# A change to a kernel

A Trainium2 kernel in raw Bass. Each change is traced through the code before it is run; then its result is given, and at the end why.

## The inputs

From the reference program:

~~~python
D_MODEL = 2048
BATCH = 1
SEQ = 256
DEPTH = 2
GRID_W = 64
CTX_LEN = 256
N_MIXERS = 2
EPS = 1e-6
GLA_HEADS = 4
GLA_KEY_DIM = D_MODEL // 2
GLA_VAL_DIM = D_MODEL
GLA_DK = GLA_KEY_DIM // GLA_HEADS
GLA_DV = GLA_VAL_DIM // GLA_HEADS
GLA_GATE_RANK = 16
GLA_GATE_NORM = 16.0
GLA_CHUNK = 64
GLA_IN_DIM = 2 * GLA_KEY_DIM + 2 * GLA_VAL_DIM
DIFF_HEAD_DIM = 128
DIFF_HEADS = D_MODEL // (2 * DIFF_HEAD_DIM)
DIFF_VAL_DIM = 2 * DIFF_HEAD_DIM
DIFF_WIDTH = DIFF_HEADS * DIFF_VAL_DIM
DIFF_IN_DIM = 4 * DIFF_WIDTH
Q_BLOCK = 128
ROPE_BASE = 10000.0
kernel_name = "hybrid_gla_diffattn_prefix_dit"
_drawn_inputs = setup_inputs
def setup_inputs(seed: int = 0) -> dict:
    key = jax.random.key(seed)
    ks = jax.random.split(key, 24)
    n_a = (DEPTH + N_MIXERS - 1) // N_MIXERS
    n_b = DEPTH // N_MIXERS
    nrm = jax.random.normal
    f32 = jnp.float32
    D = D_MODEL
    return {
        "x": nrm(ks[0], (BATCH, SEQ, D), f32),
        "c": nrm(ks[1], (BATCH, D), f32),
        "ctx": nrm(ks[2], (BATCH, CTX_LEN, D), f32),
        "c_ctx": nrm(ks[3], (D,), f32),
        "norm_w": 1.0 + 0.02 * nrm(ks[4], (DEPTH, D), f32),
        "ada_w": nrm(ks[5], (DEPTH, D, 3 * D), f32) * D ** -0.5,
        "ada_b": 0.02 * nrm(ks[6], (DEPTH, 3 * D), f32),
        "gla_w_in": nrm(ks[7], (n_a, D, GLA_IN_DIM), f32) * D ** -0.5,
        "gla_gate_a1": nrm(ks[8], (n_a, 2, D, GLA_GATE_RANK), f32) * D ** -0.5,
        "gla_gate_a2": nrm(ks[9], (n_a, 2, GLA_GATE_RANK, GLA_KEY_DIM), f32) * GLA_GATE_RANK ** -0.5,
        "gla_gate_b": 0.1 * nrm(ks[10], (n_a, 2, GLA_KEY_DIM), f32),
        "gla_gn_w": 1.0 + 0.02 * nrm(ks[11], (n_a, GLA_DV), f32),
        "gla_w_out": nrm(ks[12], (n_a, GLA_VAL_DIM, D), f32) * GLA_VAL_DIM ** -0.5,
        "diff_w_in": nrm(ks[13], (n_b, D, DIFF_IN_DIM), f32) * D ** -0.5,
        "diff_qn_w": 1.0 + 0.02 * nrm(ks[14], (n_b, 2, DIFF_HEAD_DIM), f32),
        "diff_kn_w": 1.0 + 0.02 * nrm(ks[15], (n_b, 2, DIFF_HEAD_DIM), f32),
        "diff_lam": 0.1 * nrm(ks[16], (n_b, 4, DIFF_HEAD_DIM), f32),
        "diff_subln_w": 1.0 + 0.02 * nrm(ks[17], (n_b, DIFF_VAL_DIM), f32),
        "diff_w_out": nrm(ks[18], (n_b, DIFF_WIDTH, D), f32) * DIFF_WIDTH ** -0.5,
    }
def setup_inputs(seed=0):
    import zlib
    import numpy as np
    out = dict(_drawn_inputs(seed))
    spreads = {}
    factors = {'norm_w': 3.164,
     'gla_gn_w': 5.721,
     'diff_qn_w': 8.0,
     'diff_kn_w': 8.0,
     'diff_subln_w': 8.0}
    for name, (base, spread) in spreads.items():
        noise = np.random.default_rng([zlib.crc32(name.encode()), seed]).standard_normal(out[name].shape)
        drawn = base * np.exp(spread * noise) if base else spread * noise
        out[name] = __import__('jax').numpy.asarray(drawn.astype(out[name].dtype))
    for name, factor in factors.items():
        out[name] = (out[name] * factor).astype(out[name].dtype)
    return out
~~~

## The kernel

This version passes the check below. Parts that the changes do not touch are left out, as marked.

~~~python
import math
from contextlib import ExitStack
import numpy as np
import concourse.bass as bass
from concourse import mybir
F32 = mybir.dt.float32
F32R = mybir.dt.float32r
I32 = mybir.dt.int32
ACT = mybir.ActivationFunctionType
ALU = mybir.AluOpType
AX = mybir.AxisListType
P = 128
D = 2048
NT = 4
TOK = NT * P
X0, X1, C0, C1 = range(NT)
NK = D // P
CW = 512
PAIRS = NK // 2
RING = 4
EPS = 1e-6
GRID_W = 64
ROPE_BASE = 10000.0
G_HEADS, G_DK, G_DV, G_RANK = 4, 256, 512, 16
# ... lines 25 to 33 left out
HALF_COLS = D // 2
HALVES = 8
WEIGHS = HALVES * NK
GATE0, SHIFT1, SCALE1, GATE1 = range(4)
def weigh_places():
    at_ = []
    for h in range(G_HEADS):
        c = 3 * h
        if h > 0:
            at_ += [(c, 5, 1 if h < 3 else 2), (c, 6, 1), (c, 7, 1), (c + 1, 0, 1), (c + 1, 1, 1)]
        at_ += [(c + 1, 3, 1), (c + 1, 7, 2), (c + 2, 0, 1), (c + 2, 1, 1), (c + 2, 3, 1)]
        if h < G_HEADS - 1:
            at_ += [(c + 2, 6, 2 if h < 2 else 1), (c + 3, 0, 1)]
            at_ += [(c + 3, 1, 1)] if h < 2 else []
            at_ += [(c + 3, 3, 3)]
        if h == 0:
            at_ += [(c + 3, 4, 2), (c + 3, 5, 1)]
    at_ += [(OUT0, 3, 4), (OUT0, 5, 2), (OUT0, 6, 1), (OUT0, 7, 2), (OUT0 + 1, 0, 1), (OUT0 + 1, 1, 1)]
    for c in (OUT0 + 1, OUT0 + 2):
        at_ += [(c, 3, 1), (c, 4, 2), (c, 5, 2), (c, 6, 2), (c, 7, 2), (c + 1, 0, 1), (c + 1, 1, 1)]
    at_ += [(OUT0 + 3, 3, 1), (OUT0 + 3, 4, 2), (OUT0 + 3, 5, 1)]
    for h in range(1, A_HEADS - 1):
        c = DIFF + 2 * h
        at_ += [(c, 1, 1), (c, 7, 2), (c + 1, 0, 2), (c + 1, 1, 1)]
    return at_
def weigh_table():
    table = []
    for c, p, n in weigh_places():
        at_ = c * PAIRS + p
        for _ in range(n):
            m = len(table)
            if m < WEIGHS and not (m and m % NK == 0 and at_ < table[-1] + 2) and (m < 6 * NK or c > DIFF):
                table.append(at_)
    assert len(table) == WEIGHS and table[6 * NK - 1] <= (OUT0 + 3) * PAIRS + 6
    return table
WEIGH_AT = weigh_table()
SUM_AT = [WEIGH_AT[NK * i + NK - 1] - 2 for i in range(HALVES)]
SUM_OUT = [n + 4 for n in SUM_AT]
COLUMNS_AT = {SUM_AT[3] + 4: 1, SUM_AT[5] + 2: 2}
# ... lines 73 to 75 left out
GROUPS = ((0, 4, 0, 8), (4, 4, 8, 16), (8, 4, 16, 24), (12, 2, 24, 28), (14, 2, 28, 32))
# ... lines 77 to 86 left out
def quad_landed(n):
    slot, _ = startup_slot(n)
    return 16 * sum(8 // GROUPS[group_of(m)][1] for m in range(n + 1) if startup_slot(m)[0] == slot)
# ... lines 90 to 92 left out
def landed(c, p):
    return 16 * (2 * sum(pieces(i) for i in range(c)) + pieces(c) * (p // RING + 1))
# ... lines 95 to 106 left out
    return DIFF + h + 1 + h // 2
BANKS1 = DIFF + 3 * A_HEADS // 2
V_C, V_CCTX, V_NORM, V_GATEB, V_GN, V_LAM, V_SUB, V_ROWS = 0, 16, 32, 64, 80, 84, 88, 90
class Steps:
    def __init__(self, eng, sem):
        self.eng, self.sem, self.n = eng, sem, 0
    def step(self, ins):
        ins.then_inc(self.sem, 1)
        self.n += 1
    def wait(self):
        self.eng.wait_ge(self.sem, self.n)
def build(nc, io, out):
    with ExitStack() as ctx:
        def sb(name, shape, dt=F32):
            return ctx.enter_context(nc.sbuf_tensor(name, shape, dt))
        def sem(name):
            return ctx.enter_context(nc.semaphore(name))
        hi = sb("acts_hi", [P, NK, TOK], F32R)
        lo = sb("acts_lo", [P, NK, TOK], F32R)
        w_hi = sb("w_hi", [P, RING, 2, CW], F32R)
        w_lo = sb("w_lo", [P, RING, 2, CW], F32R)
        a1 = sb("a1", [P, NK + 1, 2, 2, G_RANK], F32R)
        raw = sb("w_raw", [P, RING, 2, CW])
        ada_w = sb("ada_w", [P, 2, 4, CW])
        ada_rows = sb("ada_rows", [P, CW])
        gate_sums = sb("gate_sums", [P, CW])
        u_at = -(-nc.sbuf_base // 32) * 32
        u = sb("u", [P, NT, D])
        work_at = -(-nc.sbuf_base // 32) * 32
        work = sb("work", [P, 10752])
        ident = sb("ident_sb", [P, P])
        ones = sb("ones", [P, P])
# ... lines 139 to 146 stand in the diff
        sel = sb("sel_sb", [P, 12 + 33])
        mod = sb("mod", [P, 4, NK, 2])
        d1m = sb("d1m", [P, NT, P])
        d2m = sb("d2m", [P, NT, P])
        g_tot = sb("g_tot", [P, NT])
        stat = sb("stat", [P, 4, 8])
        x1_sq = sb("x1_sq", [P, NT, 4])
        smx = sb("softmax_stat", [P, 4, 4])
        lam = sb("lam", [P, 8])
        def view(at, *shape):
            n = int(np.prod(shape))
            v = work[:, at:at + n]
            if len(shape) == 1:
                return v
            names = "abcd"[:len(shape)]
            kw = {names[i]: shape[i] for i in range(1, len(shape))}
            return v.rearrange(f"p ({' '.join(names)}) -> p {' '.join(names)}", **kw)
        xT = view(0, NK, TOK)
        a1_raw = work[0:2 * NK, NT * D:NT * D + P * G_RANK].rearrange("e (p r) -> e p r", r=G_RANK)
        raw_quads = raw[:].rearrange("p r j n -> p (r j) n")
        u_quads = u[:].rearrange("p t (j n) -> p t j n", n=CW)
        quad_slot = [ada_w[:, 0], ada_w[:, 1], raw_quads[:, 4:8]] + [u_quads[:, t] for t in range(NT)]
        quad_slot.append(raw_quads[:, 0:4])
        vec1 = view(10240, P)
        vec2 = view(10368, P)
        lam_pr = view(10496, 2)
        qkT = view(0, 4, TOK)
        v_sb = view(2048, NT, CW)
        bcum = view(4096, 4, TOK)
        silu_g = view(4096, NT, CW)
        t0 = 6144
        ln_t = view(t0, 4, TOK)
        qh = view(t0, TOK)
        kb = view(t0 + 512, TOK)
        q2 = view(t0 + 1024, TOK)
        k2 = view(t0 + 1536, TOK)
# ... lines 183 to 193 left out
        x1T = view(0, NK, TOK)
        gate_row = view(NK * TOK, 2, CW)
# ... lines 196 to 200 left out
        kT_hi = nc.alloc_sbuf_tensor_at("kT_hi", [P, 2, TOK], F32R, offset=work_at + 4 * 5888)
        qT_hi = nc.alloc_sbuf_tensor_at("qT_hi", [P, 2, 2 * P], F32R, offset=work_at + 4 * 6912)
        kT_lo = a1[:].rearrange("p k d a r -> p (k d a r)")[:, 0:2 * TOK].rearrange("p (m t) -> p m t", m=2)
# ... lines 204 to 220 left out
        bank = [ctx.enter_context(nc.psum_tensor(f"bank{i}", [P, CW], F32)) for i in range(8)]
        def x1_bank(k):
            return bank[(4, 5, 6, 4)[k % 4] if k < 12 else (4, 5, 7, 4)[k % 4]]
        vec_in, const_in, a1_in, a2_in = (sem(n) for n in ("vec_in", "const_in", "a1_in", "a2_in"))
# ... lines 225 to 240 left out
        half_sum, half_out = sem("half_sum"), sem("half_out")
# ... lines 242 to 257 left out
        def moved(k):
            if k in ACT_TILES:
                return xT_act, ACT_TILES.index(k) + 1
            return xT_dve, k + 1 - sum(i < k for i in ACT_TILES)
# ... lines 262 to 265 left out
        a1_hi_ok, a1_ok, z_ok, zT_ok = (sem(n) for n in ("a1_hi_ok", "a1_ok", "z_ok", "zT_ok"))
        logit_ok = sem("logit_ok")
        logit_out = sem("logit_out")
# ... lines 269 to 277 left out
        u_ok = sem("u_ok")
# ... lines 279 to 305 left out
        def _(sp):
# ... lines 307 to 309 left out
            def startup_quad(n):
# ... lines 311 to 313 left out
                elif 7 <= n < 11:
                    sp.wait_ge(xt_ok, NK)
                elif 11 <= n < 13:
                    sp.wait_ge(ada_used, n - 6)
                elif n >= 13:
                    sp.wait_ge(ada_used, n - 5)
                first, count, begin, _ = GROUPS[group_of(n)]
                i, cols = n - begin, slice(first * P, (first + count) * P)
# ... lines 322 to 325 left out
            def modulation_tile(m):
# ... lines 327 to 332 left out
                first = part * D + i % 2 * HALF_COLS
                sp.dma_start(ada_tile[:, m % 2], io["ada_w"][layer][k * P:(k + 1) * P, first:first + HALF_COLS])\
# ... lines 335 to 352 left out
            def load_pair(c, p, parts):
                moves = parts(p)
                sp.wait_ge(w_split, c * PAIRS + (p + 1))
                for dst, src in moves:
                    sp.dma_start(dst, src).then_inc(raw_in[p % RING], 16)
            def side_by_side(w, first, second):
                n = CW // 2
                def parts(p):
                    slot = raw[:, p % RING]
                    return [(slot[:, :, n:CW], w[:, 2 * p:2 * p + 2, bass.ds(second, n)]),
                            (slot[:, :, 0:n], w[:, 2 * p:2 * p + 2, bass.ds(first, n)])]
                return parts
            def one_range(w, first):
                def parts(p):
                    return [(raw[:, p % RING], w[:, 2 * p:2 * p + 2, bass.ds(first, CW)])]
                return parts
            def load_chunk(c, parts, following):
                for p in range(PAIRS):
                    if p < RING:
                        if c > 0:
                            load_pair(c, p + RING, parts)
                    elif following is not None:
                        load_pair(c + 1, p - RING, following)
                    for m in range(WEIGHS):
                        if c * PAIRS + p == (6 if m < 2 else WEIGH_AT[m - 2]):
                            modulation_tile(m)
            wg = io["gla_w_in"][0].rearrange("(k p) n -> p k n", p=P)
            wo = io["gla_w_out"][0].rearrange("(k p) n -> p k n", p=P)
            wd = io["diff_w_in"][0].rearrange("(k p) n -> p k n", p=P)
            w1 = io["diff_w_out"][0].rearrange("(k p) n -> p k n", p=P)
            key0, val0, gate0 = 1024, 2048, 4096
            def q_and_k(h):
                return side_by_side(wg, h * G_DK, h * G_DK + key0)
            def gla_head(h, following):
                if h > 0:
                    sp.wait_ge(logit_ok, h * 4)
# ... lines 389 to 396 stand in the diff
                v, g = one_range(wg, h * G_DV + val0), one_range(wg, h * G_DV + gate0)
                load_chunk(c, q_and_k(h), v)
                load_chunk(c + 1, v, g)
                load_chunk(c + 2, g, following)
            def out0(j, following):
                load_chunk(j + OUT0, one_range(wo, j * CW), following)
            def k_and_v(h):
                return side_by_side(wd, h * A_DV + D, h * A_DV + 2 * D)
            def attention_head(h, following):
                c = h * 2 + DIFF
                q_and_g = side_by_side(wd, h * A_DV, h * A_DV + 3 * D)
                load_chunk(c, k_and_v(h), q_and_g)
                load_chunk(c + 1, q_and_g, following)
            def first_chunk(g):
                first, count, begin, end = GROUPS[g]
                split_at = end if count == 2 else end - 1 if g == 0 else end - 2
                for n in range(begin, split_at):
                    startup_quad(n)
                if g < 2:
                    sp.wait_ge(ada_used, 4 if g == 0 else 7)
                load_pair(0, first // 2, q_and_k(0))
                if count == 4:
                    for n in range(split_at, end):
                        startup_quad(n)
                    load_pair(0, first // 2 + 1, q_and_k(0))
            for g in range(STARTS):
                first_chunk(g)
            gla_head(0, q_and_k(1))
            for h in range(1, G_HEADS - 1):
                gla_head(h, q_and_k(h + 1))
            gla_head(G_HEADS - 1, one_range(wo, 0))
            for j in range(0, 3):
# ... lines 429 to 434 left out
            def out1(i):
                def parts(p):
                    j, kp = out1_pair(i * PAIRS + p)
# ... lines 438 to 451 left out
        def _(act):
# ... lines 453 to 455 left out
            def split(c, p):
                act.wait_ge(raw_in[p % RING], landed(c, p))
                act.wait_ge(pair_done, c * PAIRS + (p + 1))
                act.activation(w_hi[:, p % RING], raw[:, p % RING], ACT.Copy).then_inc(w_hi_ok, 1)
                for i in BY_ACT:
                    if SUM_OUT[i] == c * PAIRS + p:
# ... lines 462 to 486 left out
            act.dma_start(work[0:2 * NK, NT * D:NT * D + P * G_RANK],
# ... lines 488 to 494 left out
            def group_rows(g):
# ... lines 496 to 499 left out
                act.activation(ada_rows[:, 0:count * P], bank[6 + g % 2][:, 0:count * P], ACT.Copy).then_inc(row_ok, 1)
            def first_highs(g):
                first, count, _, _ = GROUPS[g]
                for k in range(first, first + count):
                    act.wait_ge(hf_ok, k + 1)
                    act.activation(hi[:, k, :], xT[:, k], ACT.Copy).then_inc(hi_ok, 1)
            def half_rows(i):
# ... lines 507 to 509 left out
                act.activation(ada_rows[:], bank[7][:], ACT.Copy).then_inc(half_out, 1)
            rsqrt(1, NT)
            for k in ACT_TILES:
                act.wait_ge(xt_ok, k + 1)
                act.activation(xT[:, k], bank[k % 6][:], ACT.Copy).then_inc(xT_act, 1)
# ... lines 515 to 517 left out
            act.activation(a1[:, NK].rearrange("p d a r -> p (d a r)"), ones[:, 0:4 * G_RANK], ACT.Copy)
            act.activation(a1[:, 0:NK, :, 0],
                           bank[5][:].rearrange("p (r d k) -> p k d r", r=G_RANK, d=2), ACT.Copy).then_inc(a1_hi_ok, 1)
            for g, (first, count, _, _) in enumerate(GROUPS):
                if count == 4:
                    split(0, first // 2)
                group_rows(g)
                first_highs(g)
                split(0, (first + count) // 2 - 1)
            def decays(h, n):
                b = bcum[:, n, :]
                act.wait_ge(d_ok, h * 4 + (n + 1))
                st.step(act.activation(k2, q2, ACT.Exp, scale=-1.0 / G_NORM))
                act.activation(qh, b, ACT.Exp, scale=1.0 / G_NORM)
                act.activation(kb, kb, ACT.Exp, scale=-1.0 / G_NORM)
                act.activation(q1, q1, ACT.Exp, scale=1.0 / G_NORM)
                act.activation(k1, k1, ACT.Exp, scale=-1.0 / G_NORM)
                last = 0 if n < 2 else P - 1
                act.activation(g_tot[:], b.rearrange("p (t s) -> p t s", s=P)[:, :, last], ACT.Exp,
                               scale=1.0 / G_NORM)
                st.wait()
                act.activation(q2, q2, ACT.Exp, scale=1.0 / G_NORM).then_inc(e_ok, 1)
            def head_columns_out(h):
                for i in range(4):
                    act.wait_ge(ut0_t, 4 * h + i + 1)
                    act.activation(uT0[:, h, i], bank[4 + i % 3][:], ACT.Copy,
                                   scale=cols1[:, V_GN + i:V_GN + i + 1]).then_inc(uT0_ok, 1)
            def high_out0(p):
                for k in (2 * p, 2 * p + 1):
                    act.wait_ge(uT0_ok, k + 1)
                    act.wait_ge(pair_done, (OUT0 - 1) * PAIRS + (p + 1 + RING))
                    act.activation(hi[:, k, :], uT0[:, k // 4, k % 4], ACT.Copy).then_inc(hi_ok, 1)
            def high_last(i):
                act.wait_ge(ut0_t, 12 + i + 1)
                act.activation(hi[:, 12 + i, :], bank[4 + i % 3][:], ACT.Copy,
                               scale=cols1[:, V_GN + i:V_GN + i + 1]).then_inc(hi_ok, 1)
            def gla_head(h, first):
                c = h * 3
                if not first:
                    splits(c, range(4, 8))
                splits(c + 1, range(0, 1))
# ... lines 559 to 564 stand in the diff
                    st.wait()
                    st.step(act.activation(ln_t[:, n], ln_t[:, n], ACT.Exp, scale=-1.0))
                    st.wait()
                    act.activation(ln_t[:, n], ln_t[:, n], ACT.Ln, bias=1.0).then_inc(ln_ok, 1)
                splits(c + 1, range(4, 6))
                decays(h, 0)
                splits(c + 1, range(6, 8))
                splits(c + 2, range(0, 2))
                decays(h, 1)
                splits(c + 2, range(2, 3))
                for t in range(NT):
                    if t == NT - 1:
                        act.wait_ge(pair_done, c * PAIRS + (2 * PAIRS + RING))
                    else:
                        act.wait_ge(acc_ok, h * 9 + (3 + t + 1))
                    act.activation(v_sb[:, t], bank[t][:], ACT.Copy).then_inc(freed[t], 1)
                splits(c + 2, range(3, 5))
                decays(h, 2)
                for t in range(NT):
                    act.wait_ge(freed[t], c + 2)
                act.activation(v_hi, v_sb, ACT.Copy).then_inc(v_hi_ok, 1)
                for p in range(5, 8):
                    split(c + 2, p)
                    if h == G_HEADS - 1:
                        high_out0(p - 5)
                decays(h, 3)
                for p in range(0, 4):
                    if p == 3:
                        for b in range(3):
                            act.wait_ge(at_ok, 3 * h + b + 1)
                            act.activation(at_hi[:, b], at[:, b], ACT.Copy).then_inc(at_hi_ok, 1)
                    split(c + 3, p)
                    if h == G_HEADS - 1 and p < 3:
                        high_out0(p + 3)
                for t in range(NT):
                    if t == NT - 1:
                        act.wait_ge(pair_done, c * PAIRS + (3 * PAIRS + RING))
# ... lines 602 to 620 left out
            def gates_out(layer, conds):
                for cond in range(conds):
                    for j in range(4):
                        row = sum_row(j, cond)
                        act.dma_start(gate_dram[layer, cond:cond + 1, j * CW:(j + 1) * CW], gate_sums[row:row + 1, :])\
# ... lines 626 to 634 left out
            act.wait_ge(half_out, 2)
# ... lines 636 to 648 left out
            def x1_columns_out(ks):
                for k in ks:
                    act.wait_ge(x1t_t, k + 1)
                    act.activation(x1T[:, k], x1_bank(k)[:], ACT.Copy).then_inc(x1T_ok, 1)
            def high1(k):
                act.wait_ge(x1s_ok, k + 1)
                for m in range(2):
                    x = slice(m * 2 * P, (m + 1) * 2 * P)
                    last = act.activation(hi[:, k, x], x1T[:, k, x], ACT.Identity, bias=mod[:, 2, k, m:m + 1])
# ... lines 658 to 675 left out
            for k in range(NK):
# ... lines 677 to 679 left out
                elif k == 4:
# ... lines 681 to 683 left out
            def softmax(h, parts=range(4)):
                for i in parts:
                    act.wait_ge(max_ok, h * 4 + (i + 1))
                    act.activation(probs[:, i // 2, i % 2], bank[4 + i][:], ACT.Exp, bias=smx[:, 0, i:i + 1],
                                   scale=A_D ** -0.5, accum_out=smx[:, 1, i:i + 1]).then_inc(p_ok, 1)
            BATCH = G_HEADS + 2
            def keys_high(h):
                for m in range(2):
                    act.wait_ge(kt_t, h * 2 + (m + 1))
                    act.activation(kT_hi[:, m], bank[4 + m][:], ACT.Copy).then_inc(kT_hi_ok, 1)
            def queries_high(h):
                act.wait_ge(qt_t, h + 1)
                act.activation(qT_hi[:].rearrange("p m n -> p (m n)"), bank[6][:], ACT.Copy).then_inc(qT_hi_ok, 1)
            def high_out1(p):
                for k in (2 * p, 2 * p + 1):
                    if p < 7:
                        act.wait_ge(u1T_ok, p + 1)
                        act.wait_ge(pair_done, (OUT1 - 1) * PAIRS + (p + 1 + RING))
                    else:
                        act.wait_ge(u1T_ok, A_HEADS)
                    act.activation(hi[:, k, 0:2 * P], uT1[:, k], ACT.Copy).then_inc(hi_ok, 1)
# ... lines 705 to 741 left out
            for h in range(1, A_HEADS):
                attention_head(h, True)
                if h == A_HEADS - 2:
                    act.wait_ge(half_out, HALVES)
# ... lines 746 to 778 left out
        def _(pe):
            def startup_quads(from_, to):
                for n in range(from_, to):
# ... lines 782 to 788 left out
                    elif i == 0 and g >= 2:
                        pe.wait_ge(ada_taken, g - 1)
                    quad = quad_slot[slot] if count == 4 else quad_slot[slot].rearrange("p j (a n) -> p (j a) n", a=2)
                    for k in range(per):
                        for m in range(2):
                            row = 32 * (2 * (k % 2) + m)
                            last = pe.matmul(bank[6 + g % 2][row:row + 32, 0:count * P], silu_p[:, per * i + k, :],
# ... lines 796 to 804 left out
            def half_sums(i):
                pe.wait_ge(weighed, NK * (i + 1))
                pe.wait_ge(half_out, i)
                pe.wait_ge(u_ok, NT * min(SUM_AT[i] // PAIRS // 3, G_HEADS))
# ... lines 809 to 812 left out
                for m in range(2 if i < 2 * GATE1 else 1):
                    for b in range(2):
                        row = 32 * (2 * m + b)
                        last = pe.matmul(bank[7][row:row + 32, :], sel[:, 13 - i % 2:45 - i % 2],
# ... lines 817 to 819 left out
            def column_sum(sums):
                pe.wait_ge(half_out, 2 * sums + 2)
                pe.wait_ge(u_ok, NT * G_HEADS)
# ... lines 823 to 826 left out
            def background(c, p):
                at_ = c * PAIRS + p
                for i in range(HALVES):
                    if SUM_AT[i] == at_:
                        half_sums(i)
                if at_ in COLUMNS_AT:
                    column_sum(COLUMNS_AT[at_])
            ALL = tuple((t, t) for t in range(NT))
            def project_pair(c, p, tiles, rows_stationary, frees=None, acts=None, halves=range(2)):
                pe.wait_ge(w_split, c * PAIRS + (p + 1 + RING))
                for j in halves:
# ... lines 838 to 840 left out
                    for t, b in tiles:
                        if k == 0 and frees is not None:
                            pe.wait_ge(freed[b], frees(b))
                        x = slice(t * P, (t + 1) * P)
# ... lines 845 to 855 left out
            def project(c, frees, rows_stationary, tiles=ALL, acts=None, after=None):
                for p in range(PAIRS):
# ... lines 858 to 867 left out
                pe.matmul(bank[7][:, 0:2], ones[:], lam_pr, start=True, stop=True).then_inc(lam_t, 1)
            def inverse_rms_row():
                pe.wait_ge(rs_diag, 1)
                pe.wait_ge(*moved(10))
                pe.matmul(bank[4][:], ones[:], ada_rows[:], start=True, stop=True).then_inc(rs_row_t, 1)
            def row_transposes(k0):
                for k in range(k0, k0 + 4):
                    if k > 5:
                        pe.wait_ge(*moved(k - 6))
                    for t in range(NT):
                        last = pe.transpose(bank[k % 6][:, t * P:(t + 1) * P], u[:, t, k * P:(k + 1) * P], ident[:])
                    last.then_inc(xt_ok, 1)
            def gate_weight_transposes():
                pe.wait_ge(a1_in, 16)
                pe.wait_ge(*moved(11))
                for r in range(G_RANK):
                    last = pe.transpose(bank[5][:, r * 2 * NK:(r + 1) * 2 * NK], a1_raw[:, :, r],
                                        ident[0:2 * NK, 0:2 * NK])
                last.then_inc(a1_t, 1)
            def first_pair(p, halves=range(2)):
                if p == 0:
                    pe.wait_ge(*moved(NK - 1))
                    pe.wait_ge(*moved(NK - 2))
                project_pair(0, p, ALL, False, acts=0, halves=halves)
            def gate_columns(ks):
                if ks[0] == 0:
                    pe.wait_ge(a1_ok, 1)
                    pe.wait_ge(xr_ok, NK)
                columns = a1[:].rearrange("p k d a r -> p (k d a r)")
                for k in ks:
                    w = columns[:, k * 4 * G_RANK:k * 4 * G_RANK + P]
                    pe.matmul(bank[4][:], w, hi[:, k, :], start=(k == 0), stop=False)
# ... lines 900 to 906 stand in the diff
            pe.wait_ge(cols_ok, 2)
            row_transposes(4)
            pe.wait_ge(silu_ok, 2)
            pe.wait_ge(const_in, CONSTS)
            startup_quads(0, 1)
            row_transposes(8)
            startup_quads(1, 2)
            row_transposes(12)
            startup_quads(2, 4)
            lambda_sums()
            inverse_rms_row()
            startup_quads(4, 5)
            gate_weight_transposes()
            startup_quads(5, 8)
            startup_sum(0)
            startup_quads(8, 9)
            first_pair(0)
            startup_quads(9, 13)
            first_pair(1)
            gate_columns(range(0, 4))
            startup_quads(13, 17)
            startup_sum(1)
            startup_quads(17, 18)
            first_pair(2)
            startup_quads(18, 21)
            first_pair(3)
            gate_columns(range(4, 8))
            startup_quads(21, 25)
            startup_sum(2)
            startup_quads(25, 26)
            first_pair(4)
            startup_quads(26, 28)
            first_pair(5, range(1))
            startup_sum(3)
            first_pair(5, range(1, 2))
            gate_columns(range(8, 12))
            startup_quads(28, QUADS)
            first_pair(6, range(1))
            startup_sum(4)
            first_pair(6, range(1, 2))
            gate_columns(range(12, 14))
# ... lines 948 to 962 stand in the diff
            DIAG = {X0: (6, 0), X1: (6, 384), C0: (4, 256), C1: (5, 384)}
            def tok(v, t, n=P, at_=0):
                return v[:, t * P + at_:t * P + at_ + n]
            def unit_scores(h, n):
                pe.wait_ge(til_ok, h * 4 + (n + 1))
                if n == 0:
                    pe.wait_ge(half_out, sum(at_ < (3 * h + 1) * PAIRS + 5 for at_ in SUM_AT))
                back, first = n < 2, n == 0
                score(bank[4][:, 0:256], tok(kb, C0), qB if back else qA, first)
                score(bank[5][:, 0:256], tok(kb, C1), qA if back else qB, first)
                if back:
                    score(bank[6][:, 256:384], tok(kb, X1), tok(qh, X0), first)
                    score(bank[5][:, 256:384], tok(kb, C1), tok(qh, C0))
                else:
                    score(bank[6][:, 128:256], tok(kb, X0), tok(qh, X1))
                    score(bank[4][:, 384:512], tok(kb, C0), tok(qh, C1))
                for t in range(NT):
                    b, at_ = DIAG[t]
                    low, high = slice(0, HALF), slice(HALF, P)
                    if back:
                        score(bank[b][high, at_:at_ + HALF], k1[:, t], q1[:, t])
                        col = 256 + t * HALF
                        clears = first and t == 0
                        score(bank[7][low, col:col + HALF], tok(k2, t, HALF), tok(q2, t, HALF), clears)
                        last = score(bank[7][high, col:col + HALF], tok(k2, t, HALF, HALF), tok(q2, t, HALF, HALF),
                                     clears)
                    else:
                        score(bank[b][low, at_ + HALF:at_ + P], k1[:, t], q1[:, t])
                        score(bank[b][low, at_:at_ + HALF], tok(k2, t, HALF), tok(q2, t, HALF))
                        last = score(bank[b][high, at_ + HALF:at_ + P], tok(k2, t, HALF, HALF),
                                     tok(q2, t, HALF, HALF))
                last.then_inc(unit_done, 1)
            READ = {X0: ((C0, 0, 0), (C1, 1, 0), (X0, 2, 0), (X1, 2, 256)),
# ... lines 996 to 998 left out
            def head_outputs(h):
                pe.wait_ge(v_split, h + 1)
                pe.wait_ge(d2_ok, h + 1)
                pe.wait_ge(half_out, sum(at_ < (3 * h + 3) * PAIRS for at_ in SUM_AT))
# ... lines 1003 to 1011 left out
            def head_transposes(h, tiles=range(4)):
                pe.wait_ge(u_ok, NT * (h + 1))
# ... lines 1014 to 1037 left out
            def between_out0(p):
                if p == 3:
                    pe.wait_ge(u_ok, NT * G_HEADS)
                    head_transposes(G_HEADS - 1, range(3))
                elif p == 4:
# ... lines 1043 to 1056 left out
            def later_out0(j):
                c = OUT0 + j
                def after(p):
                    if p == 3:
                        x1_transposes(range(4 * j - 4, 4 * j - 1))
                    elif p == 4:
# ... lines 1063 to 1083 left out
            def attention_scores(h):
                pe.wait_ge(qT_ok, h + 1)
                pe.wait_ge(kT_ok, h * 2 + 2)
                pe.wait_ge(half_out, sum(at_ < (DIFF + 2 * h + 2) * PAIRS + 2 for at_ in SUM_AT))
# ... lines 1088 to 1093 left out
            def weight_transposes(h):
                pe.wait_ge(a_ok, h * 2 + 2)
                for b in range(2):
                    for kt in (2 * b, 2 * b + 1):
                        for t in range(2):
                            at_ = (kt % 2) * 256 + t * P
                            last = pe.transpose(bank[4 + b][:, at_:at_ + P], probs[:, t, 0, kt * P:(kt + 1) * P], ident[:])
# ... lines 1101 to 1108 left out
            def output_transposes(h):
                pe.wait_ge(u_ok, NT * G_HEADS + 2 * h + 2)
# ... lines 1111 to 1128 left out
            def output_pair(s):
                j, kp = out1_pair(s)
                c, p = OUT1 + s // PAIRS, s % PAIRS
                pe.wait_ge(w_split, c * PAIRS + (p + 1 + RING))
                for e in range(2):
# ... lines 1134 to 1136 left out
                    for t in range(2):
# ... lines 1138 to 1140 left out
                        x = slice(t * P, (t + 1) * P)
# ... lines 1142 to 1148 left out
            for s in range(4 * PAIRS):
# ... lines 1150 to 1153 left out
        def _(dve):
            st = Steps(dve, dve_step)
            def complete(n, c, t, tiles=NT):
                if t == tiles - 1:
                    dve.wait_ge(pair_done, c * PAIRS + (PAIRS + RING))
                else:
                    dve.wait_ge(acc_ok, n + (t + 1))
            def low(c, p):
                dve.wait_ge(w_hi_ok, c * PAIRS + (p + 1))
                dve.tensor_tensor(w_lo[:, p % RING], raw[:, p % RING], w_hi[:, p % RING].bitcast(F32), ALU.subtract)\
                    .then_inc(w_split, 1)
                at_ = c * PAIRS + p
                for i in range(HALVES):
                    if SUM_OUT[i] == at_ and i not in BY_ACT:
                        add_half(i)
                for m in range(WEIGHS):
                    if WEIGH_AT[m] == at_:
                        weigh(m)
            def weigh(m):
# ... lines 1173 to 1175 left out
                elif k == 0:
# ... lines 1177 to 1180 left out
                for cond in range(2 if i < 2 * GATE1 else 1):
# ... lines 1182 to 1184 left out
                    else:
                        last = dve.scalar_tensor_tensor(acc, ada_tile[:, m % 2], by, acc, ALU.mult, ALU.add)
                last.then_inc(weighed, 1)
            def add_half(i):
                dve.wait_ge(half_sum, i + 1)
                if 2 * SHIFT1 <= i < 2 * GATE1:
                    dve.wait_ge(half_out, i)
                    dve.tensor_tensor(ada_rows[:], ada_rows[:], bank[7][:], ALU.add).then_inc(half_out, 1)
                else:
                    dve.wait_ge(gate_b_in, 8 * 16 * (1 if i < 2 else 2))
                    rows = slice(0, P if i < 2 else P // 2)
                    dve.tensor_tensor(gate_sums[rows], gate_sums[rows], bank[7][rows], ALU.add).then_inc(half_out, 1)
# ... lines 1197 to 1199 left out
            def newton(width, done=None):
# ... lines 1201 to 1205 left out
                st.step(dve.tensor_scalar(s, s, -0.5, 1.5, ALU.mult, ALU.add))
# ... lines 1207 to 1214 left out
            def mean_squares(width, count):
                dve.tensor_scalar(stat[:, 1, 0:width], stat[:, 0, 0:width], 1.0 / count, EPS, ALU.mult, ALU.add)\
# ... lines 1217 to 1230 left out
            def take_group(g):
                first, count, _, _ = GROUPS[g]
                dve.wait_ge(mod_sum, g + 1)
                tiles = slice(first, first + count)
                dve.tensor_tensor(mod[:, 0:2, tiles],
                                  bank[6 + g % 2][:, 0:4 * count].rearrange("p (n s m) -> p s n m", s=2, m=2),
                                  cols2[:, 0:2 * NK].rearrange("p (s k) -> p s k", s=2)[:, :, tiles].unsqueeze(3)
                                  .broadcast_to([P, 2, count, 2]), ALU.add).then_inc(ada_taken, 1)
            def take_columns(sums, s):
                dve.wait_ge(mod_sum, STARTS + sums)
                dve.tensor_tensor(mod[:, s - 1].rearrange("p (j n) m -> p j n m", j=4),
                                  bank[7][:, 0:32].rearrange("p (n j m) -> p j n m", j=4, m=2),
                                  cols2[:, s * NK:(s + 1) * NK].rearrange("p (j n) -> p j n", j=4).unsqueeze(3)
                                  .broadcast_to([P, 4, 4, 2]), ALU.add).then_inc(ada_taken, 1)
            def scale_columns(layer, taken):
# ... lines 1246 to 1248 left out
                st.step(dve.scalar_tensor_tensor(s, s, 1.0, w, ALU.add, ALU.mult))
                st.wait()
            def modulated(layer):
                def emit(k, dst, src):
                    for m in range(2):
                        x = slice(m * 2 * P, (m + 1) * 2 * P)
                        last = dve.tensor_scalar(dst[:, x], src[:, x], mod[:, 2 * layer + 1, k, m:m + 1],
                                                 mod[:, 2 * layer, k, m:m + 1], ALU.mult, ALU.add)
# ... lines 1257 to 1265 left out
            def first_group(g):
                first, count, _, _ = GROUPS[g]
                last = first + count - 1
                if count == 4:
                    low(0, first // 2)
                take_group(g)
                dve.wait_ge(ada_taken, g + 1)
                s = mod[:, 1, first:last + 1]
                w = cols1[:, V_NORM + first:V_NORM + last + 1].unsqueeze(2).broadcast_to([P, count, 2])
                st.step(dve.scalar_tensor_tensor(s, s, 1.0, w, ALU.add, ALU.mult))
                st.wait()
                emit = modulated(0)
                for k in range(first, last + 1):
                    dve.wait_ge(xr_ok, k + 1)
                    emit(k, xT[:, k], xT[:, k]).then_inc(hf_ok, 1)
                    if k > first:
# ... lines 1282 to 1300 left out
            st.step(dve.tensor_scalar(lam[:, 3:4], lam[:, 2:3], LAMBDA_INIT, None, ALU.add))
            dve.wait_ge(a1_hi_ok, 1)
            dve.tensor_tensor(a1[:, 0:NK, :, 1],
                              bank[5][:].rearrange("p (r d k) -> p k d r", r=G_RANK, d=2),
# ... lines 1305 to 1311 left out
            def unit_tildes(h, n, between):
                back = n < 2
                b = bcum[:, n, :]
                b64, b128 = tokens(b, HALF), tokens(b, P)
                mid, split_at, tot = (HALF // 2, HALF, 0) if back else (HALF // 2 - 1, HALF - 1, P - 1)
                near, far = (slice(0, HALF), slice(HALF, P)) if back else (slice(HALF, P), slice(0, HALF))
# ... lines 1318 to 1331 left out
                dve.tensor_tensor(q1, q1, tokens(q, P)[:, :, near], ALU.mult)
                dve.tensor_tensor(k1, k1, tokens(k, P)[:, :, far], ALU.mult)
                st.wait()
                one, two, between = (X1, X0, C0) if back else (X0, X1, C1)
                dve.tensor_copy(qB[:, one * P:(one + 1) * P], qh[:, one * P:(one + 1) * P])
                st.step(dve.tensor_scalar(qB[:, two * P:(two + 1) * P], qh[:, two * P:(two + 1) * P],
                                          g_tot[:, one:one + 1], None, ALU.mult))
                st.wait()
                dve.tensor_scalar(qA, qB, g_tot[:, between:between + 1], None, ALU.mult).then_inc(til_ok, 1)
            DIAG = {X0: (2, 0), X1: (2, 384), C0: (0, 256), C1: (1, 384)}
            def value_lows(h):
                dve.wait_ge(v_hi_ok, h + 1)
                dve.tensor_tensor(v_lo[:], v_sb, v_hi.bitcast(F32), ALU.subtract).then_inc(v_split, 1)
            def low_out0(p):
                for k in (2 * p, 2 * p + 1):
                    dve.wait_ge(hi_ok, NK + k + 1)
                    dve.tensor_tensor(lo[:, k, :], uT0[:, k // 4, k % 4], hi[:, k, :].bitcast(F32), ALU.subtract)\
                        .then_inc(acts_ok, 1)
            def low_last(i):
                dve.wait_ge(hi_ok, NK + 12 + i + 1)
                dve.scalar_tensor_tensor(lo[:, 12 + i, :], bank[4 + i % 3][:], cols1[:, V_GN + i:V_GN + i + 1],
                                         hi[:, 12 + i, :].bitcast(F32), ALU.mult, ALU.subtract).then_inc(acts_ok, 1)
            def gla_head(h, first):
                c = h * 3
                if not first:
                    lows(c, range(4, 8))
                lows(c + 1, range(0, 3))
                for t in range(NT):
                    complete(h * 9, c, t)
                    if t < 2:
                        dve.tensor_scalar(qkT[:, t], bank[t][:], G_DK ** -0.5, None, ALU.mult).then_inc(freed[t], 1)
                    else:
# ... lines 1364 to 1377 stand in the diff
                    st.wait()
                    for t in range(NT):
                        src, dst = ln_t[:, n, t * P:(t + 1) * P], bcum[:, n, t * P:(t + 1) * P]
                        if n < 2:
                            src, dst = src[:, ::-1], dst[:, ::-1]
                        last = dve.tensor_tensor_scan(dst, ones[:], src, 0.0, ALU.mult, ALU.add)
                    if n == 1:
                        low(c + 1, 3)
                st.step(last)
                st.wait()
                unit_tildes(h, 0, (c + 1, range(4, 6)))
                lows(c + 1, range(6, 8))
                lows(c + 2, range(0, 2))
                unit_tildes(h, 1, (c + 2, ()))
                lows(c + 2, range(2, 4))
                unit_tildes(h, 2, (c + 2, range(4, 5)))
                d2 = bank[7][:, 256:512].rearrange("p (t s) -> p t s", s=HALF)
                for half in range(2):
                    r = slice(half * HALF, (half + 1) * HALF)
                    last = dve.copy_predicated(d2m[r, :, r], mask2[r].unsqueeze(1).broadcast_to([HALF, NT, HALF]), d2[r])
                last.then_inc(d2_ok, 1)
                if h < G_HEADS - 1:
                    lows(c + 2, range(5, 7))
                    unit_tildes(h, 3, (c + 2, range(7, 8)))
                    value_lows(h)
                    lows(c + 3, range(0, 3))
                else:
                    low(c + 2, 5)
                    low_out0(0)
                    low(c + 2, 6)
                    unit_tildes(h, 3, (c + 2, range(7, 8)))
# ... lines 1409 to 1424 left out
                for t in (C0, C1, X0, X1):
                    b, col = DIAG[t]
                    last = dve.tensor_tensor(at[:, b, col:col + P], d1m[:, t, :], d2m[:, t, :], ALU.add)
# ... lines 1428 to 1435 left out
                for t in range(NT):
                    dve.scalar_tensor_tensor(o_sb[:, t], bank[4 + t][:], stat[:, 2, t:t + 1],
                                             silu_g[:, t], ALU.mult, ALU.mult).then_inc(u_ok, 1)
# ... lines 1439 to 1448 left out
            def after_layer0(j):
# ... lines 1450 to 1462 left out
                for t in range(NT):
                    x1 = u[:, t, bass.ds(j * CW, CW)]
                    dve.wait_ge(freed[t], c + 1)
                    dve.tensor_tensor(x1, y_part[:, t], x1, ALU.add).then_inc(x1_ok, 1)
# ... lines 1467 to 1472 left out
            st.step(dve.tensor_reduce(stat[:, 0, 0:NT], x1_sq[:], AX.X, ALU.add))
# ... lines 1474 to 1477 left out
            def scaled1(k):
                dve.wait_ge(x1T_ok, k + 1)
                for m in range(2):
                    x = slice(m * 2 * P, (m + 1) * 2 * P)
# ... lines 1482 to 1484 left out
            def remainder1(k):
                dve.wait_ge(hi_ok, 2 * NK + k + 1)
                for m in range(2):
                    x = slice(m * 2 * P, (m + 1) * 2 * P)
                    last = dve.scalar_tensor_tensor(lo[:, k, x], x1T[:, k, x], mod[:, 2, k, m:m + 1],
                                                    hi[:, k, x].bitcast(F32), ALU.add, ALU.subtract)
# ... lines 1491 to 1516 left out
            def rotate(n, tmp, i, normed_into, between):
# ... lines 1518 to 1522 left out
                return dve.tensor_tensor(normed_into, a, b, ALU.add)
            def squares(dst, src, groups):
                st.step(dve.tensor_tensor(dst, src, src, ALU.mult))
                st.wait()
                st.step(dve.tensor_reduce(stat[:, 0, 0:groups],
                                          flat(dst).rearrange("p (g d) -> p g d", g=groups), AX.X, ALU.add))
# ... lines 1529 to 1623 left out
            def gated(h):
# ... lines 1625 to 1630 left out
                for t in range(2):
                    dve.scalar_tensor_tensor(o1[:, t], o1[:, t], stat[:, 2, t:t + 1], silu_ag[:, t], ALU.mult, ALU.mult)\
                        .then_inc(u_ok, 1)
# ... lines 1634 to 1680 left out
            def result(j):
                if j >= 2:
                    dve.wait_ge(y_out[j % 2], 32)
                for t in range(2):
# ... lines 1685 to 1687 left out
                    else:
                        dve.wait_ge(pair_done, OUT1 * PAIRS + (OUT1_DONE[j] + RING))
                    dve.tensor_tensor(y, bank[b][:], gate1[:, j * CW:(j + 1) * CW], ALU.mult).then_inc(freed[b], 1)
                    dve.wait_ge(freed[b], BANKS1 + j // 2 + 1)
                    dve.tensor_tensor(y, y, u[:, t, j * CW:(j + 1) * CW], ALU.add).then_inc(y_ok, 1)
# ... lines 1693 to 1705 left out
def constants():
    n = 2 * P
    row = np.repeat(np.arange(n // GRID_W), GRID_W).astype(np.float32)
# ... lines 1709 to 1711 left out
    ang = np.concatenate([row[:, None] * freq] * 2 + [col[:, None] * freq] * 2, axis=1)
    sign = np.tile(np.repeat(np.float32([-1, 1]), A_D // 4), 2)
    j, i = np.arange(P)[:, None], np.arange(P)[None, :]
    part, row = np.arange(P) // 32, np.arange(P)[:, None] % 32
    two = row == np.arange(4)[None, :] % 2
    j_of, m_of = np.arange(8)[None, :] // 2, np.arange(8)[None, :] % 2
    return {
# ... lines 1719 to 1721 left out
        "sel": np.concatenate([two * (part[:, None] % 2 == np.arange(4)[None, :] // 2),
                               (part[:, None] == 2 * m_of + j_of % 2) * (row == j_of // 2),
# ... lines 1724 to 1739 left out
~~~

## The check

Each version is built for the chip and then run in the instruction-level simulator with its race detector on. The run must end, and the outputs must be finite and agree with the reference within bounds. A version can fail by a data race, a semaphore race, a deadlock, NaN or inf, wrong values, a read of memory that it has not written, or a refusal by the build. The simulator fills memory that was never written with NaN and refuses most reads of bytes that still belong to an earlier tile.

## Change 1, to the kernel above

~~~diff
--- before.py
+++ after.py
@@ -139,8 +139,8 @@
         mask1 = sb("mask1_sb", [P, P], I32)
         mask2 = sb("mask2_sb", [P, HALF], I32)
         zT_at = -(-nc.sbuf_base // 32) * 32
-        zT = sb("gate_zT", [4 * G_RANK, TOK])
-        a2 = sb("gate_a2", [4 * G_RANK, G_DK])
+        zT = sb("gate_zT", [P, TOK])
+        a2 = sb("gate_a2", [P, G_DK])
         cols1 = sb("cols1", [P, V_ROWS])
         cols2 = sb("cols2", [P, 96])
         silu_p = sb("silu_p", [P, NK, 32])
@@ -389,8 +389,8 @@
                 else:
                     sp.wait_ge(const_in, CONSTS)
                     gate_biases(0)
-                for row in range(0, 4 * G_RANK, G_RANK):
-                    dr = row // (2 * G_RANK)
+                for row in range(0, P, G_RANK):
+                    dr = row // (2 * G_RANK) % 2
                     sp.dma_start(a2[row:row + G_RANK],
                                  io["gla_gate_a2"][0, dr][:, bass.ds(h * G_DK, G_DK)]).then_inc(a2_in, 16)
                 c = h * 3
@@ -559,6 +559,9 @@
                 if not first:
                     head_columns_out(h - 1)
                 splits(c + 1, range(1, 4))
+                if first:
+                    act.wait_ge(zT_ok, 1)
+                    act.activation(zT[4 * G_RANK:P], bank[4][0:4 * G_RANK, :], ACT.Copy).then_inc(zT_ok, 1)
                 for n in range(4):
                     act.wait_ge(logit_out, h * 4 + (n + 1))
                     st.step(act.activation(ln_t[:, n], bcum[:, n], ACT.Abs))
@@ -900,7 +903,7 @@
                     last = pe.matmul(bank[4][:], w, lo[:, k, :], start=False, stop=(k == NK - 1))
                 if ks[-1] == NK - 1:
                     last.then_inc(z_ok, 1)
-                    pe.wait_ge(zT_ok, 1)
+                    pe.wait_ge(zT_ok, 2)
             for t in range(NT):
                 pe.wait_ge(x_in[t], 16)
             row_transposes(0)
@@ -948,15 +951,14 @@
             first_pair(7)
             gate_columns(range(14, 16))
             def gate_logits(h):
-                pe.wait_ge(a2_in, h * 64 + 64)
+                pe.wait_ge(a2_in, h * 128 + 128)
                 pe.wait_ge(uT0_ok, 4 * h)
-                for n in (0, 2, 1, 3):
-                    rows = slice(2 * G_RANK, 4 * G_RANK) if n < 2 else slice(0, 2 * G_RANK)
-                    if n == 3:
-                        pe.wait_ge(logit_out, h * 4 + 1)
-                    elif n == 0:
-                        pe.wait_ge(u_ok, h * NT)
-                    pe.matmul(bank[4 + n % 3][:], a2[rows, (n % 2) * P:(n % 2 + 1) * P], zT[rows],
+                pe.wait_ge(half_out, sum(at_ < (3 * h + 1) * PAIRS for at_ in SUM_AT))
+                pe.wait_ge(u_ok, h * NT)
+                for n in range(4):
+                    first = 2 * G_RANK * (2 * (n % 2) + 1 - n // 2)
+                    rows = slice(first, first + 2 * G_RANK)
+                    pe.matmul(bank[4 + n][:], a2[rows, (n % 2) * P:(n % 2 + 1) * P], zT[rows],
                               start=True, stop=True).then_inc(logit_ok, 1)
             def score(out_, k_part, q_part, start=False):
                 return pe.matmul(out_, k_part, q_part, start=start, stop=True, skip_group_check=True)
@@ -1364,14 +1366,14 @@
                         dve.tensor_copy(qkT[:, t], bank[t][:]).then_inc(freed[t], 1)
                 if first:
                     dve.wait_ge(z_ok, 1)
-                    dve.tensor_copy(zT[:], bank[4][0:4 * G_RANK, :]).then_inc(zT_ok, 1)
+                    dve.tensor_copy(zT[0:4 * G_RANK], bank[4][0:4 * G_RANK, :]).then_inc(zT_ok, 1)
                 else:
                     dve.wait_ge(u_ok, h * NT)
                 for n in range(4):
-                    dve.wait_ge(logit_ok, h * 4 + (1, 3, 3, 4)[n])
+                    dve.wait_ge(logit_ok, h * 4 + (n + 1))
                     dr = 1 if n < 2 else 0
                     bias = cols1[:, bass.ds(h * 2 + (V_GATEB + 8 * dr + n % 2), 1)]
-                    dve.tensor_scalar(bcum[:, n], bank[4 + n % 3][:], bias, None, ALU.add).then_inc(logit_out, 1)
+                    dve.tensor_scalar(bcum[:, n], bank[4 + n][:], bias, None, ALU.add).then_inc(logit_out, 1)
                 for n in range(4):
                     dve.wait_ge(ln_ok, h * 4 + (n + 1))
                     st.step(dve.scalar_tensor_tensor(ln_t[:, n], bcum[:, n], 0.0, ln_t[:, n], ALU.min, ALU.subtract))
~~~

### Trace

1. The diff, hunk by hunk.
- Allocation: `zT` becomes [128, 512] and `a2` becomes [128, 256], both from 64 partitions.
- SP `gla_head`: eight loads of 16 rows into `a2` on `a2_in`, with `dr = row // 32 % 2`.
- ACT `gla_head`, first head only: waits `zT_ok` 1, copies `bank[4][0:64]` to `zT[64:128]`, increments `zT_ok`.
- PE `gate_columns`: waits `zT_ok` 2 instead of 1.
- PE `gate_logits`: `a2_in` at `h*128+128`, a new `half_out` wait, `u_ok` wait moved up, `logit_out` wait removed, order 0..3, banks 4..7, new `rows`.
- DVE `gla_head`: copy to `zT[0:64]`, `logit_ok` at `h*4+n+1`, reads `bank[4 + n]`.

2. Space. Bytes per partition are unchanged: 2048 for `zT`, 1024 for `a2`. Only the partition count grows, so `zT_at` and later offsets stay.

3. Loads of `a2`. Rows 0, 16, ..., 112 give `dr` 0,0,1,1,0,0,1,1. Eight increments of 16 make 128 per head, so PE waits for 128, 256, 384, 512. Can loads of head h+1 fill the count of head h? `sp.wait_ge(logit_ok, h * 4)` holds them until the four matmuls of the previous head complete, and those come after the previous full count. The same wait protects the overwrite of `a2`.

4. Rows. `first = 32 * (2 * (n % 2) + 1 - n // 2)` gives 32, 96, 0, 64 for n = 0..3.
- n=0: rows 32:64, `dr` 1.
- n=1: rows 96:128, `dr` 1; `zT[96:128]` is `bank[4][32:64]`.
- n=2: rows 0:32, `dr` 0.
- n=3: rows 64:96, `dr` 0; `zT[64:96]` is `bank[4][0:32]`.

This agrees with the DVE's `dr = 1 if n < 2 else 0`. Both operands start at the same partition, and the Trainium skill (TensorE: Matmul & The Clock Gate) names 0/32/64/96 as the tile positions. The four row tiles write four different banks, so the row-tile collision does not arise. All 128 rows of `zT` and `a2` are written before this read.

5. The new ACT copy. It reads PSUM partitions 0..63 and writes SBUF partitions 64..127, fp32, both quadrant-aligned. The Trainium skill states no rule on a shifted output for ScalarE, so legality is not settled by the printed lines. Ordering on `bank[4]`: the DVE copy waits `z_ok` 1 and increments `zT_ok` to 1 on completion; ACT then reads, so the two reads never overlap; PE waits for 2 before `gate_logits` overwrites the bank. Is the wait for 1 ambiguous? The second increment comes from the instruction behind that wait, so only the DVE increment can meet it.

6. Where PE blocks. `pe.wait_ge(zT_ok, 2)` is inside `gate_columns` under `ks[-1] == NK - 1`, called as `gate_columns(range(14, 16))` directly after `first_pair(7)`. At that point PE has issued pairs 0..7 of chunk 0 and nothing of chunk 1. No later PE instruction issues until `zT_ok` is 2.

7. What stands before the second increment on ACT. In `gla_head(0, first)` with c = 0 the order is `splits(c + 1, range(0, 1))`, then `splits(c + 1, range(1, 4))`, then the new copy. The body of `splits` is left out; its use beside `split(c + 2, p)` shows it as `split` over the range. Each `split` has `act.wait_ge(pair_done, c * PAIRS + (p + 1))`. With PAIRS = 8, `split(1, p)` needs `pair_done` at 9, 10, 11, 12 for p = 0..3.

8. What `pair_done` reaches. The increments are left out, but the waits fix the offset. `complete` waits `c * PAIRS + (PAIRS + RING)` for the end of chunk c, so the end of chunk 0 is 12, and pair index i done gives i + 1 + 4. Check against the ring: `split(1, 3)` overwrites `w_hi[:, 3]`, last used by pair 7, whose completion gives 12. The figures agree. So after `first_pair(7)` completes `pair_done` is 12, and all four splits pass without chunk 1 on PE. The suspected cycle through `pair_done` does not exist.

9. The other wait in `split`: `raw_in[p % RING]` at `landed(1, p)`. SP issues `load_pair(1, p - RING)` in `load_chunk(0, ...)` for p = 4..7, each behind `w_split >= 8 + (p - RING + 1)` = 9..12. With the same offset (`project_pair` waits `p + 1 + RING`), 9..12 are the lows of pairs 4..7 of chunk 0, which PE needed for `first_pair(7)`. Before these, SP waits `const_in` and issues the `a2` loads; `modulation_tile` 0 and 1 sit at index 6, with their lines left out. None of this depends on PE past `gate_columns`, because the DVE in the passing version runs `lows(c + 1, range(0, 3))` before its `zT` copy, which already needs splits (1,0)..(1,2) and their loads while PE stood at `zT_ok` 1.

10. The new dependence is `split(1, 3)` alone, at index 11. Its load needs `w_split` 12, met by `low(0, 7)`. On SP, `modulation_tile(0)` and `(1)` come after the p = 6 load and before the p = 7 load, which is `load_pair(1, 3)`. Their waits are left out; as the first users of `ada_tile[:, m % 2]` they can depend on start-up work, all issued on PE before `first_pair(7)`. The `BY_ACT` branch needs `SUM_OUT[i]` = 11. `WEIGH_AT` starts 11, 15, 15, 16, 17, 19, 22, 22, 24, 25, 27, 27, 27, 28, 28, 29, so `SUM_AT[0]` = 27 and `SUM_OUT[0]` = 31; the branch is not taken. Lines between `splits(1, 0..1)` and the hunk show only `head_columns_out` for later heads. ACT reaches the copy, and PE is released.

11. `bank[7]`, new for n=3. Earlier users include `half_sums`, `head_outputs` and `unit_scores`. The `half_out` wait counts `SUM_AT` below 8, 32, 56, 80. For h=1, `SUM_AT[0]` = 27 counts, read out at index 31 by `add_half` in `low(3, 7)`, inside `lows(c, range(4, 8))`, before the DVE's `logit_ok` wait: no cycle. The second batch must start at 29+2 or later: 29 and 30 are dropped, then 31, 32, 33, 35, 39, 39, 40, 41, 43, 46, 46, 48, 49, 51, 51, 51, giving `SUM_AT[1]` = 49, out at 53, below 56. The third runs 53, 54, 55, 56, 57, 59, 63, 63, 64, 65, 67, 70, 72, 75, 75, 75, giving 73, out at 77, below 80. The fourth falls later than 80 + 5. No sum lands between the logits and their read. `u_ok >= h * NT` covers the `o_sb` reads of `bank[4 + t]`, and through DVE order the `d2` read. At h=0 the start-up reads of `bank[7]` by `take_group` precede the `hf_ok` increments that PE's chunk 0 depends on.

12. After the logits. The next PE write to banks 4..7 is `unit_scores(h, 0)` behind `til_ok`, which follows `ln_ok`, which follows each `logit_out`. The removed `logit_out` wait guarded reuse of `bank[4]` by n=3, which now has its own bank. Each DVE read waits the increment of its own matmul, and matmuls complete in program order per the same TensorE page.

13. Weighing. No race, cycle or index fault follows from the printed lines. The riskiest new access is the matmul into `bank[7]`, closed by the `half_out` and `u_ok` waits; the residual risks are a build refusal of operands at partition 96 or of the shifted ACT copy. The version is expected to pass.

Verdict before the run: it passes the check (chance of passing: 62 in 100).

### Result

The version passed the check. It also gave the right result on a Trainium2 chip.

## Why change 1 passed

A near version failed with a data race:

~~~text
PsumBankConflict: PSUM bank conflict (core 0): Activation READ(bank4) and the earlier DVE READ(bank4) both use PSUM bank 4, partitions 0-31, and nothing orders them: the earlier instruction is DVE instruction #115 and engine Activation is only synchronized with DVE instructions through #107.
Prior Instruction I-11127 : DVE TensorCopy wait:S[z_ok]>=1 out=[dt.float32@gate_zT_set:[[512, 64], [1, 512]]] in=[dt.float32@bank4_set:[[512, 64], [1, 512]]]  update:S[zT_ok]++1
Current Instruction I-1355 : ACT Activation wait:S[z_ok]>=1 out=[dt.float32@gate_zT_set+32768:[[512, 64], [1, 512]]] in=[dt.float32@bank4_set:[[512, 64], [1, 512]], 0, 1, 0] func=ActivationFunctionType.Copy  update:S[zT_ok]++1
~~~

From that version to this one:

~~~diff
--- before.py
+++ after.py
@@ -561,5 +561,5 @@
                 splits(c + 1, range(1, 4))
                 if first:
-                    act.wait_ge(z_ok, 1)
+                    act.wait_ge(zT_ok, 1)
                     act.activation(zT[4 * G_RANK:P], bank[4][0:4 * G_RANK, :], ACT.Copy).then_inc(zT_ok, 1)
                 for n in range(4):
@@ -960,5 +960,5 @@
                     rows = slice(first, first + 2 * G_RANK)
                     pe.matmul(bank[4 + n][:], a2[rows, (n % 2) * P:(n % 2 + 1) * P], zT[rows],
-                              start=True, stop=True, tile_position=(first, 0)).then_inc(logit_ok, 1)
+                              start=True, stop=True).then_inc(logit_ok, 1)
             def score(out_, k_part, q_part, start=False):
                 return pe.matmul(out_, k_part, q_part, start=start, stop=True, skip_group_check=True)
~~~

The weakest place is the new second reader of `bank[4]`. The DVE copy `zT[0:4 * G_RANK]` and the ACT copy `zT[4 * G_RANK:P]` both read `bank[4][0:4 * G_RANK, :]`, partitions 0 to 63, which is two quadrants.

The deciding rule comes from the Trainium skill (PSUM — Partial Sum Buffer): two engines on one bank and quadrant at once collide, reads against reads included. The message applies the same rule.

In the near version both copies waited only on `z_ok` 1. That orders each copy after the matmuls but not after the other copy. The message names the pair: I-11127 (DVE) and I-1355 (ACT), both with `wait:S[z_ok]>=1`, on bank 4, partitions 0-31.

The line `act.wait_ge(zT_ok, 1)` keeps the passing version right. Only the DVE copy can raise `zT_ok` to 1, because the ACT increment sits behind that wait. `pe.wait_ge(zT_ok, 2)` then holds `gate_logits` until both reads are complete and all 128 rows of `zT` are written.

Before the change, the DVE copy was the only reader of this result, so no such order was needed. No chip run of the near version is shown (not run); by the skill page, an overlap there would raise `PSUM_COLLISION` and could return wrong data.

The trace in hindsight. Step 5 decided it: it ordered the ACT read of `bank[4]` after the DVE read through `zT_ok` 1. Step 13 ranked the `bank[7]` matmul as riskiest, while the near version failed on the `bank[4]` reads.



The build and the right result on the chip settle both open doubts: matmul operands starting at partition 96, and the ACT copy from partitions 0..63 to 64..127.

Several steps rested on left-out lines:
- Step 7 inferred the body of `splits`.
- Step 8 inferred the `pair_done` increments.
- Step 10 guessed the waits of `modulation_tile`.
- Step 11 depended on the unprinted `OUT0` and the unprinted call site of `gate_logits`.

To carry over. When a change adds a second engine reading a PSUM bank and quadrant that another engine also reads, check that one reader is ordered after the other's completion. A shared wait on the producing matmul does not order the two reads.
